# Reordering of the input-projection evacuations and weight splits around the log-sigmoid chain on ScalarE and VectorE

A Trainium2 kernel in raw Bass, reviewed for correctness before it was run.

## The reference

~~~python
import math
import jax, jax.numpy as jnp
from jax import lax
import numpy as np
D_MODEL = 1024
BATCH = 1
SEQ = 1024
DEPTH = 1
DEC_BATCH = 1
DEC_SEQ = 64
PAST_LEN = 2048
CHUNK = 64
HEAD_DIM = 64
SWA_HEADS = 8
SWA_KV_HEADS = 2
SWA_GROUP = SWA_HEADS // SWA_KV_HEADS
WINDOW = 128
WIN_CHUNKS = WINDOW // CHUNK
BAND = (WIN_CHUNKS + 1) * CHUNK
FOX_HEADS = 8
FOX_BLOCK = 128
N_BUCKETS = 32
MAX_DISTANCE = 128
D_FF = -(-8 * D_MODEL // (3 * 256)) * 256
EPS = 1e-6
NEG = -1e30
SCALE = HEAD_DIM ** -0.5
FORGET_BIAS = 3.0
QA_W = SWA_HEADS * HEAD_DIM
KVA_W = SWA_KV_HEADS * HEAD_DIM
FOX_W = FOX_HEADS * HEAD_DIM
F_OFF = QA_W + 2 * KVA_W + 3 * FOX_W
N_IN = F_OFF + FOX_HEADS + 2 * D_MODEL
kernel_name = 'hybrid_swa_sink_fox_stream_step'
def rmsnorm(x, g):
    xf = x.astype(jnp.float32)
    xf = xf * lax.rsqrt(jnp.mean(xf * xf, axis=-1, keepdims=True) + EPS)
    return (xf * g.astype(jnp.float32)).astype(x.dtype)
def t5_bucket(rel):
    half = N_BUCKETS // 2
    max_exact = half // 2
    ret = jnp.where(rel > 0, half, 0)
    n = jnp.abs(rel)
    nf = jnp.maximum(n, 1).astype(jnp.float32)
    large = max_exact + (jnp.log(nf / max_exact) / math.log(MAX_DISTANCE / max_exact)
                         * (half - max_exact)).astype(jnp.int32)
    large = jnp.minimum(large, half - 1)
    return ret + jnp.where(n < max_exact, n, large)
def t5_bias(rel_table, rel):
    b = rel_table[t5_bucket(rel)].astype(jnp.float32)
    b = b.reshape(rel.shape[0], rel.shape[1], SWA_KV_HEADS, SWA_GROUP)
    return jnp.transpose(b, (2, 3, 0, 1))
def in_proj(h, w_in, b_in):
    B, T, _ = h.shape
    z = jnp.einsum('btd,dn->btn', h, w_in) + b_in
    splits = [QA_W, QA_W + KVA_W, QA_W + 2 * KVA_W, QA_W + 2 * KVA_W + FOX_W,
              QA_W + 2 * KVA_W + 2 * FOX_W, F_OFF, F_OFF + FOX_HEADS, F_OFF + FOX_HEADS + D_MODEL]
    qa, ka, va, qb, kb, vb, fl, ga, gb = jnp.split(z, splits, axis=-1)
    qa = qa.reshape(B, T, SWA_KV_HEADS, SWA_GROUP, HEAD_DIM)
    ka = ka.reshape(B, T, SWA_KV_HEADS, HEAD_DIM)
    va = va.reshape(B, T, SWA_KV_HEADS, HEAD_DIM)
    qb = qb.reshape(B, T, FOX_HEADS, HEAD_DIM)
    kb = kb.reshape(B, T, FOX_HEADS, HEAD_DIM)
    vb = vb.reshape(B, T, FOX_HEADS, HEAD_DIM)
    lf = jax.nn.log_sigmoid(fl.astype(jnp.float32))
    return qa, ka, va, qb, kb, vb, lf, ga, gb
def sink_attention(q, k, v, bias, mask, sink):
    s = jnp.einsum('nqkgd,nskd->nkgqs', q, k).astype(jnp.float32) * SCALE + bias
    s = jnp.where(mask, s, NEG)
    sk = sink.astype(jnp.float32).reshape(SWA_KV_HEADS, SWA_GROUP)[None, :, :, None, None]
    m = jnp.maximum(jnp.max(s, axis=-1, keepdims=True), sk)
    p = jnp.exp(s - m)
    p = p / (jnp.sum(p, axis=-1, keepdims=True) + jnp.exp(sk - m))
    return jnp.einsum('nkgqs,nskd->nqkgd', p.astype(v.dtype), v)
def fox_attend(q, k, v, cq, ck, q_pos, k_pos):
    s = jnp.einsum('bqhd,bshd->bhqs', q, k).astype(jnp.float32) * SCALE
    s = s + jnp.transpose(cq, (0, 2, 1))[..., :, None] - jnp.transpose(ck, (0, 2, 1))[..., None, :]
    s = jnp.where(k_pos[None, :] <= q_pos[:, None], s, NEG)
    p = jax.nn.softmax(s, axis=-1)
    return jnp.einsum('bhqs,bshd->bqhd', p.astype(v.dtype), v)
def merge_and_ffn(x, ya, yb, ga, gb, w_oa, w_ob, w_out, g_ffn, w_gu, w_down):
    ya_d = jnp.einsum('bte,ed->btd', ya, w_oa)
    yb_d = jnp.einsum('bte,ed->btd', yb, w_ob)
    merged = jax.nn.sigmoid(ga) * ya_d + jax.nn.sigmoid(gb) * yb_d
    x = x + jnp.einsum('btd,de->bte', merged, w_out)
    h = rmsnorm(x, g_ffn)
    a, u = jnp.split(jnp.einsum('btd,df->btf', h, w_gu), 2, axis=-1)
    return x + jnp.einsum('btf,fd->btd', jax.nn.silu(a) * u, w_down)
def layer_prompt(x, g_mix, w_in, b_in, rel_table, sink, w_oa, w_ob, w_out, g_ffn, w_gu, w_down):
    B, T, _ = x.shape
    nC = T // CHUNK
    h = rmsnorm(x, g_mix)
    qa, ka, va, qb, kb, vb, lf, ga, gb = in_proj(h, w_in, b_in)
    q = qa.reshape(B * nC, CHUNK, SWA_KV_HEADS, SWA_GROUP, HEAD_DIM)
    pad = ((0, 0), (WIN_CHUNKS * CHUNK, 0), (0, 0), (0, 0))
    kp = jnp.pad(ka, pad).reshape(B, nC + WIN_CHUNKS, CHUNK, SWA_KV_HEADS, HEAD_DIM)
    vp = jnp.pad(va, pad).reshape(B, nC + WIN_CHUNKS, CHUNK, SWA_KV_HEADS, HEAD_DIM)
    kband = jnp.concatenate([kp[:, i:i + nC] for i in range(WIN_CHUNKS + 1)], axis=2)
    vband = jnp.concatenate([vp[:, i:i + nC] for i in range(WIN_CHUNKS + 1)], axis=2)
    kband = kband.reshape(B * nC, BAND, SWA_KV_HEADS, HEAD_DIM)
    vband = vband.reshape(B * nC, BAND, SWA_KV_HEADS, HEAD_DIM)
    j = jnp.arange(BAND, dtype=jnp.int32)
    i = jnp.arange(CHUNK, dtype=jnp.int32)
    bias = t5_bias(rel_table, (j[None, :] - WIN_CHUNKS * CHUNK) - i[:, None])
    kvalid = (jnp.arange(nC, dtype=jnp.int32)[:, None] * CHUNK + j[None, :] - WIN_CHUNKS * CHUNK) >= 0
    mask = jnp.broadcast_to(kvalid[None], (B, nC, BAND)).reshape(B * nC, 1, 1, 1, BAND)
    ya = sink_attention(q, kband, vband, bias, mask, sink).reshape(B, T, QA_W)
    c = jnp.cumsum(lf, axis=1)
    k_pos = jnp.arange(T, dtype=jnp.int32)
    def fox_block(bi):
        start = bi * FOX_BLOCK
        qs = lax.dynamic_slice_in_dim(qb, start, FOX_BLOCK, axis=1)
        cq = lax.dynamic_slice_in_dim(c, start, FOX_BLOCK, axis=1)
        q_pos = start + jnp.arange(FOX_BLOCK, dtype=jnp.int32)
        return fox_attend(qs, kb, vb, cq, c, q_pos, k_pos)
    yb = lax.map(fox_block, jnp.arange(T // FOX_BLOCK, dtype=jnp.int32))
    yb = jnp.transpose(yb, (1, 0, 2, 3, 4)).reshape(B, T, FOX_W)
    x = merge_and_ffn(x, ya, yb, ga, gb, w_oa, w_ob, w_out, g_ffn, w_gu, w_down)
    state = (ka[:, T - WINDOW:], va[:, T - WINDOW:], kb, vb, lf.astype(x.dtype))
    return x, state
def layer_sample(x, ck_a, cv_a, ck_b, cv_b, clf_b, g_mix, w_in, b_in, rel_table, sink,
                 w_oa, w_ob, w_out, g_ffn, w_gu, w_down):
    Bd, Tn, _ = x.shape
    h = rmsnorm(x, g_mix)
    qa, ka, va, qb, kb, vb, lf, ga, gb = in_proj(h, w_in, b_in)
    q_pos = PAST_LEN + jnp.arange(Tn, dtype=jnp.int32)
    ka_all = jnp.concatenate([ck_a, ka], axis=1)
    va_all = jnp.concatenate([cv_a, va], axis=1)
    ka_pos = jnp.concatenate([PAST_LEN - WINDOW + jnp.arange(WINDOW, dtype=jnp.int32), q_pos])
    bias = t5_bias(rel_table, ka_pos[None, :] - q_pos[:, None])
    qc = q_pos // CHUNK
    kc = ka_pos // CHUNK
    mask = ((kc[None, :] <= qc[:, None]) & (kc[None, :] >= qc[:, None] - WIN_CHUNKS))[None, None, None]
    ya = sink_attention(qa, ka_all, va_all, bias, mask, sink).reshape(Bd, Tn, QA_W)
    kb_all = jnp.concatenate([ck_b, kb], axis=1)
    vb_all = jnp.concatenate([cv_b, vb], axis=1)
    c = jnp.cumsum(jnp.concatenate([clf_b.astype(jnp.float32), lf], axis=1), axis=1)
    kb_pos = jnp.arange(PAST_LEN + Tn, dtype=jnp.int32)
    yb = fox_attend(qb, kb_all, vb_all, c[:, PAST_LEN:], c, q_pos, kb_pos).reshape(Bd, Tn, FOX_W)
    x = merge_and_ffn(x, ya, yb, ga, gb, w_oa, w_ob, w_out, g_ffn, w_gu, w_down)
    state = (ka_all[:, Tn:], va_all[:, Tn:], kb, vb, lf.astype(x.dtype))
    return x, state
def setup_inputs(seed: int = 0) -> dict:
    key = jax.random.key(seed)
    ks = jax.random.split(key, 20)
    f32 = jnp.float32
    def nrm(k, shape, scale):
        return jax.random.normal(k, shape, f32) * scale
    x_prompt = nrm(ks[0], (BATCH, SEQ, D_MODEL), 1.0)
    x_sample = nrm(ks[1], (DEC_BATCH, DEC_SEQ, D_MODEL), 1.0)
    cache_swa_k = nrm(ks[2], (DEPTH, DEC_BATCH, WINDOW, SWA_KV_HEADS, HEAD_DIM), 1.0)
    cache_swa_v = nrm(ks[3], (DEPTH, DEC_BATCH, WINDOW, SWA_KV_HEADS, HEAD_DIM), 1.0)
    cache_fox_k = nrm(ks[4], (DEPTH, DEC_BATCH, PAST_LEN, FOX_HEADS, HEAD_DIM), 1.0)
    cache_fox_v = nrm(ks[5], (DEPTH, DEC_BATCH, PAST_LEN, FOX_HEADS, HEAD_DIM), 1.0)
    cache_fox_logf = jax.nn.log_sigmoid(FORGET_BIAS + nrm(ks[6], (DEPTH, DEC_BATCH, PAST_LEN, FOX_HEADS), 0.3))
    g_mix = 1.0 + nrm(ks[7], (DEPTH, D_MODEL), 0.02)
    w_in = nrm(ks[8], (DEPTH, D_MODEL, N_IN), D_MODEL ** -0.5)
    w_in = w_in.at[:, :, F_OFF:F_OFF + FOX_HEADS].multiply(0.1)
    b_in = nrm(ks[9], (DEPTH, N_IN), 0.02).at[:, F_OFF:F_OFF + FOX_HEADS].add(FORGET_BIAS)
    rel_bias = nrm(ks[10], (N_BUCKETS, SWA_HEADS), 0.1)
    sinks = nrm(ks[11], (DEPTH, SWA_HEADS), 0.5)
    w_oa = nrm(ks[12], (DEPTH, QA_W, D_MODEL), QA_W ** -0.5)
    w_ob = nrm(ks[13], (DEPTH, FOX_W, D_MODEL), FOX_W ** -0.5)
    w_out = nrm(ks[14], (DEPTH, D_MODEL, D_MODEL), D_MODEL ** -0.5)
    g_ffn = 1.0 + nrm(ks[15], (DEPTH, D_MODEL), 0.02)
    w_gu = nrm(ks[16], (DEPTH, D_MODEL, 2 * D_FF), D_MODEL ** -0.5)
    w_down = nrm(ks[17], (DEPTH, D_FF, D_MODEL), D_FF ** -0.5)
    g_final = 1.0 + nrm(ks[18], (D_MODEL,), 0.02)
    return {'x_prompt': x_prompt, 'x_sample': x_sample,
            'cache_swa_k': cache_swa_k, 'cache_swa_v': cache_swa_v,
            'cache_fox_k': cache_fox_k, 'cache_fox_v': cache_fox_v, 'cache_fox_logf': cache_fox_logf,
            'g_mix': g_mix, 'w_in': w_in, 'b_in': b_in, 'rel_bias': rel_bias, 'sinks': sinks,
            'w_oa': w_oa, 'w_ob': w_ob, 'w_out': w_out, 'g_ffn': g_ffn, 'w_gu': w_gu,
            'w_down': w_down, 'g_final': g_final}
def reference(x_prompt, x_sample, cache_swa_k, cache_swa_v, cache_fox_k, cache_fox_v, cache_fox_logf,
              g_mix, w_in, b_in, rel_bias, sinks, w_oa, w_ob, w_out, g_ffn, w_gu, w_down, g_final):
    xp = x_prompt
    xs = x_sample
    p_ak, p_av, p_bk, p_bv, p_lf = [], [], [], [], []
    s_ak, s_av, s_bk, s_bv, s_lf = [], [], [], [], []
    for l in range(DEPTH):
        xp, (ak, av, bk, bv, lf) = layer_prompt(
            xp, g_mix[l], w_in[l], b_in[l], rel_bias, sinks[l],
            w_oa[l], w_ob[l], w_out[l], g_ffn[l], w_gu[l], w_down[l])
        p_ak.append(ak); p_av.append(av); p_bk.append(bk); p_bv.append(bv); p_lf.append(lf)
        xs, (ak, av, bk, bv, lf) = layer_sample(
            xs, cache_swa_k[l], cache_swa_v[l], cache_fox_k[l], cache_fox_v[l], cache_fox_logf[l],
            g_mix[l], w_in[l], b_in[l], rel_bias, sinks[l],
            w_oa[l], w_ob[l], w_out[l], g_ffn[l], w_gu[l], w_down[l])
        s_ak.append(ak); s_av.append(av); s_bk.append(bk); s_bv.append(bv); s_lf.append(lf)
    y_prompt = rmsnorm(xp, g_final)
    y_sample = rmsnorm(xs, g_final)
    return (y_prompt, y_sample,
            jnp.stack(p_ak), jnp.stack(p_av), jnp.stack(p_bk), jnp.stack(p_bv), jnp.stack(p_lf),
            jnp.stack(s_ak), jnp.stack(s_av), jnp.stack(s_bk), jnp.stack(s_bv), jnp.stack(s_lf))
_drawn_inputs = setup_inputs
def setup_inputs(seed=0):
    import zlib
    import numpy as np
    out = dict(_drawn_inputs(seed))
    spreads = {}
    factors = {'cache_fox_logf': 64.0,
     'g_mix': 2.847,
     'rel_bias': 8.0,
     'sinks': 64.0,
     'g_ffn': 3.899,
     'g_final': 8.402}
    for name, (base, spread) in spreads.items():
        noise = np.random.default_rng([zlib.crc32(name.encode()), seed]).standard_normal(out[name].shape)
        drawn = base * np.exp(spread * noise) if base else spread * noise
        out[name] = __import__('jax').numpy.asarray(drawn.astype(out[name].dtype))
    for name, factor in factors.items():
        out[name] = (out[name] * factor).astype(out[name].dtype)
    return out
~~~

## The kernel before

This version passed the check below.

Parts that the change does not touch are left out, as marked.

~~~python
from contextlib import ExitStack
import concourse.bass as bass
from concourse import mybir
F32 = mybir.dt.float32
F32R = mybir.dt.float32r
ALU = mybir.AluOpType
ACT = mybir.ActivationFunctionType
AX_X = mybir.AxisListType.X
P = 128
D = 1024
KD = D // P
SEQ, DEC, PAST = 1024, 64, 2048
T = SEQ + DEC
NPT = SEQ // P
NT = NPT + 1
HD = 64
CHUNK, WINDOW = 64, 128
FF = 2816
NFF = FF // P
EPS = 1e-6
NEG = -1e30
LOWEST = -3e38
SCALE = HD ** -0.5
N_BUCKETS, MAX_DISTANCE = 32, 128
QA, KA, VA, QB, KB, VB = 0, 4, 5, 6, 10, 14
NZ = 18
F_OFF = NZ * P
GATE_A = F_OFF + 8
GATE_B = GATE_A + D
N_IN = GATE_B + D
THIRDS = [(0, 384), (384, 768), (768, T)]
GROUPS = [(0, 4, 0, 512, [(0, 512)]), (4, 5, 512, 576, [(0, 288), (288, 576)])]
REL = 384
BLOCKS = [(KA, KA * P), (VA, VA * P)]
# ... lines 35 to 40 left out
NB = len(BLOCKS)
B_QA, B_KB, B_VB, B_QB, B_GATE = 2, 6, 10, 14, 18
N_DENSE = 3 * NB
EARLY = 18
CH_G = [NB, NB + 82]
OFF_C, OFF_D, OFF_E, OFF_F = 0, 8, 16, 60
N_STREAM = 136
N_UNITS = 140
# ... lines 49 to 66 left out
def build_program(nc, x_prompt, x_sample, cache_swa_k, cache_swa_v, cache_fox_k, cache_fox_v, cache_fox_logf,
# ... lines 68 to 95 left out
    zg_d = nc.dram_tensor("zg_d", [NB, P, T], F32, kind="Internal").ap()
    ab_d = nc.dram_tensor("ab_d", [2, P, KD, T], F32, kind="Internal").ap()
    negc_d = nc.dram_tensor("negc_d", [8, T + PAST], F32, kind="Internal").ap()
    relrow_d = nc.dram_tensor("relrow_d", [8, REL], F32, kind="Internal").ap()
    with ExitStack() as ctx:
# ... lines 101 to 131 left out
        SPROB, PROBT, OTOK, OTH, OTL, STG = H0 + 104448, H0 + 112896, H0 + 121600, H0 + 122624, H0 + 126976, H0 + 131328
# ... lines 133 to 203 left out
        ps = ctx.enter_context(nc.psum_tensor("ps", [P, 8, 512], F32))
        sems = {}
        def sem(name):
            if name not in sems:
                sems[name] = ctx.enter_context(nc.semaphore(name))
# ... lines 209 to 642 left out
        def _(a):
# ... lines 644 to 657 left out
            def norm_hi(dst, R, tag, t, c0):
                for q in range(2):
                    a.wait_ge(sem("turned"), 2 * (turned[tag] + t) + q + 1)
                    nc.scalar.copy(dst[:, 4 * q:4 * q + 4, c0:c0 + R],
                                   ps[:, norm_bank(t, q), :].rearrange("p (k c) -> p k c", k=4)[:, :, 0:R]) \
                        .then_inc(sem("turned_hi"), 1)
            def square_a(t):
                R = rows_of(t)
                a.wait_ge(sem(f"xa_landed{t % 4}"), 16 * (t // 4 + 1))
                if t >= 2:
                    a.wait_ge(sem("turned"), 2 * (t - 1))
                norm_square(xa[0:R, t % 4, :], xn[0:R, t % 2, :], R, "a", t)
            def evac(p):
                n, s = block_of(p)
                c0, c1 = THIRDS[s]
                if s == 0 and n >= 4:
                    if is_saved(n - 2):
                        a.wait_ge(sem(f"zg_saved{n % 2}"), 16 * saves(n - 2))
                    if is_tok(n - 2):
                        a.wait_ge(misc_done, turn_index[("tok", n - 2, 2)] + 1)
                a.wait_ge(z_pe, p + 1)
                out = zkv[:, n, c0:c1] if n < 2 else stg[:, n % 2, c0:c1]
                col = BLOCKS[n][0]
                nc.scalar.activation(out, ps[:, bank_of(p), 0:c1 - c0], ACT.Identity, bias=bin_cols[:, col:col + 1]) \
                    .then_inc(z_evac, 1)
                if s == 2:
                    split_hi(n + 2, n % 2)
            def exp(n):
                u = units[n]
                R, W = u["rows"], u["width"]
                c = slice(n % 4, n % 4 + 1)
                a.wait_ge(m_ready, n + 1)
                if u["kind"] == "swa":
                    nc.scalar.activation(sinkexp[0:R, c], u["first"], ACT.Exp, bias=negm[0:R, c])
                probs = score_room(u)[:, 0:W]
                nc.scalar.activation(probs, probs, ACT.Exp, bias=negm[0:R, c], accum_out=rowsum[0:R, c]).then_inc(p_ready, 1)
            def turned_hi(ev):
                if ev[0] == "tok":
                    return
                a.wait_ge(misc_ready, turn_index[ev] + 1)
                if ev[0] == "ot":
                    u = units[ev[1]]
                    R, t, p = u["rows"], u["t"], u["pair"]
                    if p and t in (0, 4):
                        a.wait_ge(sem(f"ab_saved{t // 4}"), 32 * p)
                    ins = nc.scalar.copy(ot_hi[:, P * t:P * t + R], ps[:, 7, 0:R])
                elif ev[0] == "cache":
                    _, i, c = ev
                    for e in range(2):
                        rows = slice(64 * e, 64 * e + 64)
                        ins = nc.scalar.copy(ks[i % 2][rows, e, 512 * c:512 * c + 512], ps[rows, 7, :])
                else:
                    i = ev[1]
                    if i >= 2:
                        a.wait_ge(sem(f"abs_saved{i % 2}"), 64 * (i // 2))
                    ins = nc.scalar.copy(ots_hi[:, i % 2, :], ps[0:HD, 7, 0:P])
                ins.then_inc(misc_hi_done, 1)
            def stage_hi(what):
                kind, p = what[:2]
                if kind == "new":
                    i = p
                    a.wait_ge(sem("new_landed"), 128 * (i + 1))
                    if i:
                        a.wait_ge(s_ready, units[N_STREAM + i - 1]["piece1"])
                    nc.scalar.copy(ks[i % 2][:, :, PAST:], ks_new[:, :, :]).then_inc(new_hi_done, 1)
                    nc.scalar.mul(qs_hi[:, :, :], qs_raw[:, :, :], SCALE).then_inc(new_hi_done, 1)
                    return
                e, s = what[2], p % 2
                if kind == "k":
                    a.wait_ge(sem(f"k_landed{s}"), 64 * ((p - 4) // 2 + 1))
                    nc.scalar.copy(k_stack[s][:, e, :], kz[s][:, e, 0:SEQ]).then_inc(k_hi_done, 1)
                else:
                    a.wait_ge(sem(f"q_landed{s}"), 64 * (p // 2 + 1))
                    w = T if p < 4 else SEQ
                    if p >= 4:
                        a.wait_ge(k_lo_done, 2 * (p - 4) + 2)
                    nc.scalar.mul(q_hi[s][:, e, 0:w], qz[s][:, e, 0:w], SCALE).then_inc(q_hi_done, 1)
            square_a(0)
            for t in range(NT):
                norm_sqrt(rows_of(t), "a", t)
                if t + 1 < NT:
                    square_a(t + 1)
                if t >= 1:
                    norm_hi(h_hi, rows_of(t - 1), "a", t - 1, P * (t - 1))
                if t == 2 or t == 3:
                    split_hi(t - 2, t - 2)
                if t == 4:
                    a.wait_ge(small_landed, 16 * 8)
                    a.wait_ge(sem("wf_zero"), 1)
                    nc.scalar.copy(wf_s[:, :, 0:8], wf_raw[:, :, :]).then_inc(sem("wf_split"), 1)
                    a.wait_ge(sem("bin_ready"), 1)
                if t >= 6:
                    evac(t - 6)
            norm_hi(h_hi, rows_of(NT - 1), "a", NT - 1, P * (NT - 1))
            evac(3)
            a.wait_ge(consts_made, 3)
            nc.scalar.copy(ident_r[:, :], ident[:, :]).then_inc(sem("consts_act"), 1)
            nc.scalar.copy(causal_r[:, :], causal[:, :]).then_inc(sem("consts_act"), 1)
            for e in range(2):
                rows = slice(64 * e, 64 * e + 64)
                nc.scalar.copy(causal_s[rows, :], causal[rows, rows]).then_inc(sem("consts_act"), 1)
            evac(4)
            evac(5)
            a.wait_ge(sem("lf_step"), 1)
            nc.scalar.activation(expo[:, :], expo[:, :], ACT.Exp).then_inc(sem("lf_exp"), 1)
            a.wait_ge(sem("lf_step"), 2)
            nc.scalar.activation(logp[:, :], onep[:, :], ACT.Ln).then_inc(sem("lf_ln"), 1)
            a.wait_ge(z_evac, 6)
            for kv in range(2):
                rows = slice(64 * kv, 64 * kv + 64)
                nc.scalar.copy(ka_stack[rows, kv, 0:SEQ], zkv[rows, 0, 0:SEQ]).then_inc(sem("s_k_hi"), 1)
                nc.scalar.copy(ka_stack[rows, kv, SEQ + WINDOW:], zkv[rows, 0, SEQ:T]).then_inc(sem("s_k_hi"), 1)
            for p in range(6, 9):
                evac(p)
            a.wait_ge(sem("s_prep_pe"), 4)
            for kv in range(2):
                rows = slice(64 * kv, 64 * kv + 64)
                nc.scalar.copy(ka_stack[rows, kv, SEQ:SEQ + WINDOW], ps[rows, 7, 0:P]).then_inc(sem("s_k_hi"), 1)
            for p in range(9, 12):
                evac(p)
            stage_hi(("q", 0, 0))
            evac(12)
            stage_hi(("q", 0, 1))
            evac(13)
            evac(14)
            evac(15)
            exp(0)
            evac(16)
            for n in range(N_STREAM):
                if n + 1 < N_STREAM:
                    exp(n + 1)
                p = piece_at(n - 1)
                if p is not None:
                    evac(p)
                empty_groups(a, nc.scalar.copy, 0, units[n])
                for ev in turns_at[n]:
                    turned_hi(ev)
                for what in splits_at[n]:
                    stage_hi(what)
            exp(N_STREAM)
            evac(86)
            turned_hi(("ot", N_STREAM - 1))
            for s in range(4):
                d = 87 + 4 * s
                empty_groups(a, nc.scalar.copy, 0, units[N_STREAM + s])
                if s < 3:
                    turned_hi(("cache", s + 1, 0))
                evac(d)
                if s < 3:
                    turned_hi(("cache", s + 1, 1))
                    turned_hi(("cache", s + 1, 2))
                evac(d + 1)
                if s < 3:
                    turned_hi(("cache", s + 1, 3))
                turned_hi(("ots", s))
                if s < 3:
                    stage_hi(("new", s + 1))
                evac(d + 2)
                if s < 3:
                    exp(N_STREAM + s + 1)
                    evac(d + 3)
            for g, (t0, nt, tok0, ntok, slices) in enumerate(GROUPS):
                b = CH_G[g]
                r = rooms[g]
                x1, silu, act, as_hi, h2_hi = r["x1"], r["silu"], r["act"], r["as_hi"], r["h2_hi"]
                def gates(j):
                    a.wait_ge(sem(f"g_landed{g}{j % 2}"), 16 * (j // 2 + 1))
                    g_in = r[f"g_in{j % 2}"]
                    nc.scalar.activation(g_in[:, :, :], g_in[:, :, :], ACT.Sigmoid).then_inc(sem(f"gate{g}"), 1)
                def merged_hi(j):
                    a.wait_ge(sem(f"c{g}_sum"), j + 1)
                    nc.scalar.copy(r["mg_hi"][:, j, 0:ntok], r["tmp_b"][:, 0:ntok]).then_inc(sem(f"c{g}_hi"), 1)
                gates(0)
                for j in range(KD):
                    if g or j:
                        split_hi(b + j + 1, (j + 1) % 2)
                    if j:
                        merged_hi(j - 1)
                    if g == 1 and j < 2:
                        final_norm(range(0, 2) if j == 0 else range(2, GROUPS[0][1]))
                    if j + 1 < KD:
                        gates(j + 1)
                merged_hi(KD - 1)
                for half in range(2):
                    with a.Fori(0, 2) as i:
                        for q in range(2):
                            split_hi(b + OFF_D + 4 * half + 2 * i + q + 1, (q + 1) % 2)
                tag = f"d{g}"
                def square_d(t):
                    R = rows_of(t0 + t)
                    a.wait_ge(sem(f"{tag}_x1"), nt + t + 1)
                    if t >= 2:
                        a.wait_ge(sem("turned"), 2 * (turned[tag] + t - 1))
                    norm_square(x1[0:R, t, :], yn[0:R, t % 2, :], R, tag, t)
                if g == 1:
                    for parity in range(2):
                        a.wait_ge(sem(f"y_stored0{parity}"), 16 * ((GROUPS[0][1] + 1 - parity) // 2))
                square_d(0)
                for t in range(nt):
                    norm_sqrt(rows_of(t0 + t), tag, t)
                    if t + 1 < nt:
                        square_d(t + 1)
                    if t >= 1:
                        norm_hi(h2_hi, rows_of(t0 + t - 1), tag, t - 1, P * (t - 1))
                norm_hi(h2_hi, rows_of(t0 + nt - 1), tag, nt - 1, P * (nt - 1))
                def e_block(f, n, par, first):
                    split_hi(n + 1, 1)
                    split_hi(n + 2, 0)
                    if not first:
                        a.wait_ge(sem(f"e{g}_act"), len(slices) * (f - 1))
                    for s, (c0, c1) in enumerate(slices):
                        nc.scalar.activation(silu[:, par, c0:c1], ps[:, 4 * par + s, 0:c1 - c0], ACT.Silu) \
                            .then_inc(sem(f"e{g}_silu"), 1)
                for q in range(2):
                    e_block(q, b + OFF_E + 2 * q, q, True)
                with a.Fori(1, NFF // 2) as i:
                    for q in range(2):
                        e_block(2 * i + q, b + OFF_E + 4 * i + 2 * q, q, False)
                def act_hi(m, kt, par, first):
# ... lines 877 to 893 left out
                def final_norm(tiles, g=g, t0=t0, nt=nt, x1=x1):
                    tag = f"y{g}"
                    def square_y(t):
                        R = rows_of(t0 + t)
# ... lines 898 to 910 left out
        def _(v):
            def split_lo(n, slot):
                v.wait_ge(w_hi_done, n + 1)
                nc.vector.tensor_tensor(w_lo[:, slot, :], w_raw[:, slot, :], w_hi[:, slot, :].bitcast(F32), ALU.subtract) \
# ... lines 915 to 938 left out
            def scores(n):
                u = units[n]
                R = u["rows"]
# ... lines 942 to 957 left out
                v.wait_ge(part_done, u["piece1"])
                nc.vector.tensor_reduce(negm[0:R, n % 4:n % 4 + 1], maxpart[0:R, n % 4, 0:len(u["pieces"])], AX_X,
                                        ALU.max, negate=True).then_inc(m_ready, 1)
            chain = [0]
            def chained(ins):
                chain[0] += 1
                ins.then_inc(sem("o_self"), 1)
                v.wait_ge(sem("o_self"), chain[0])
            def normalise(n):
                u = units[n]
                R, e, tl = u["rows"], u["e"], u["slot"]
                c = slice(n % 4, n % 4 + 1)
                v.wait_ge(p_ready, n + 1)
                if u["kind"] == "swa":
                    chained(nc.vector.tensor_tensor(rowsum[0:R, c], rowsum[0:R, c], sinkexp[0:R, c], ALU.add))
                chained(nc.vector.reciprocal(rinv[0:R, c], rowsum[0:R, c]))
                v.wait_ge(o_ready, n + 1)
                if u["kind"] == "new":
                    for h in range(2):
                        rows = slice(64 * h, 64 * h + 64)
                        ins = nc.vector.tensor_scalar(o_tok[rows, tl, 0:HD], ps[rows, 6, HD * h:HD * h + HD], rinv[rows, c],
                                                      None, ALU.mult)
                else:
                    ins = nc.vector.tensor_scalar(o_tok[0:R, tl, HD * e:HD * e + HD], ps[0:R, 6, 0:HD], rinv[0:R, c], None,
                                                  ALU.mult)
                ins.then_inc(o_evac, 1)
            def turned_lo(ev):
                if ev[0] == "tok":
                    _, n, part = ev
                    v.wait_ge(misc_ready, turn_index[ev] + 1)
                    if n > B_KB:
                        v.wait_ge(sem(f"tok_stored_{'abs'[part]}"), 16 * (n - B_KB))
                    if part < 2:
                        ins = nc.vector.tensor_copy(tokst[:, 4 * part:4 * part + 4, :], ps[:, 7, :].rearrange("p (t c) -> p t c", t=4))
                    else:
                        ins = nc.vector.tensor_copy(tokst[0:DEC, NPT, :], ps[0:DEC, 7, 0:P])
                    ins.then_inc(misc_done, 1)
                    return
                v.wait_ge(misc_hi_done, hi_index[ev] + 1)
                if ev[0] == "ot":
                    u = units[ev[1]]
                    R, t, p = u["rows"], u["t"], u["pair"]
                    if p and t in (0, 4):
                        v.wait_ge(sem(f"ab_saved{t // 4}"), 32 * p)
                    cols = slice(P * t, P * t + R)
                    ins = nc.vector.tensor_tensor(ot_lo[:, cols], ps[:, 7, 0:R], ot_hi[:, cols].bitcast(F32), ALU.subtract)
                elif ev[0] == "cache":
                    _, i, c = ev
                    for e in range(2):
                        ins = stack_lo(ks[i % 2], lambda rows, cc: ps[rows, 7, cc], e, slice(512 * c, 512 * c + 512), slice(0, 512))
                else:
                    i = ev[1]
                    ins = nc.vector.tensor_tensor(ots_lo[:, i % 2, :], ps[0:HD, 7, 0:P], ots_hi[:, i % 2, :].bitcast(F32), ALU.subtract)
                ins.then_inc(misc_done, 1)
            def stage_lo(what):
                kind, p = what[:2]
                upper = slice(64, 128)
                if kind == "new":
                    i = p
                    v.wait_ge(new_hi_done, 2 * i + 1)
                    nc.vector.tensor_tensor(ks[i % 2][upper, :, PAST:], ks_new[upper, :, :], ks[i % 2][upper, :, PAST:].bitcast(F32),
                                            ALU.subtract).then_inc(new_lo_done, 1)
                    v.wait_ge(new_hi_done, 2 * i + 2)
                    scaled_rest(qs_lo[:, :, :], qs_raw[:, :, :], qs_hi[:, :, :]).then_inc(new_lo_done, 1)
                    return
                e, s = what[2], p % 2
                if kind == "k":
                    v.wait_ge(k_hi_done, 2 * (p - 4) + e + 1)
                    nc.vector.tensor_tensor(k_stack[s][upper, e, :], kz[s][upper, e, 0:SEQ], k_stack[s][upper, e, :].bitcast(F32),
                                            ALU.subtract).then_inc(k_lo_done, 1)
                else:
                    v.wait_ge(q_hi_done, 2 * p + e + 1)
                    w = T if p < 4 else SEQ
                    scaled_rest(q_lo[s][:, e, 0:w], qz[s][:, e, 0:w], q_hi[s][:, e, 0:w]).then_inc(q_lo_done, 1)
            nc.vector.memset(one[:, :], 1.0).then_inc(sem("dve_fill"), 1)
            nc.vector.memset(wf_s[:, :, :].bitcast(F32), 0.0).then_inc(sem("wf_zero"), 1)
            norm_recip(P, "a", 0)
            v.wait_ge(gmix_landed, 16)
            for t in range(NT):
                R = rows_of(t)
                norm_scale(xn[0:R, t % 2, :], xa[0:R, t % 4, :], gmix_row, R, "a", t)
                if t + 1 < NT:
                    norm_recip(rows_of(t + 1), "a", t + 1)
                if t >= 1:
                    norm_lo(h_lo, h_hi, rows_of(t - 1), "a", t - 1, P * (t - 1))
                if t == 2 or t == 3:
                    split_lo(t - 2, t - 2)
                if t == 2:
                    v.wait_ge(sem("setup_pe"), 2)
                    nc.vector.tensor_copy(relrow[:, :], ps[0:8, 0, 0:REL]).then_inc(sem("relrow_ready"), 1)
                    nc.vector.tensor_copy(bin_cols[:, :], ps[:, 1, 0:34]).then_inc(sem("bin_ready"), 1)
                if t == 4:
                    v.wait_ge(sem("wf_split"), 1)
                    nc.vector.tensor_tensor(wf_s[:, :, 32:40], wf_raw[:, :, :], wf_s[:, :, 0:8].bitcast(F32), ALU.subtract) \
                        .then_inc(sem("wf_split"), 1)
            norm_lo(h_lo, h_hi, rows_of(NT - 1), "a", NT - 1, P * (NT - 1))
            for s, (c0, c1) in enumerate(THIRDS):
                v.wait_ge(sem("f_pe"), s + 1)
                nc.vector.tensor_copy(logp[:, c0:c1], ps[32:40, 4 + s, 0:c1 - c0]).then_inc(sem("f_part"), 1)
                v.wait_ge(sem("f_part"), s + 1)
                nc.vector.scalar_tensor_tensor(out=logit[:, c0:c1], in0=ps[0:8, 4 + s, 0:c1 - c0], scalar=bf_col[:, :],
                                               in1=logp[:, c0:c1], op0=ALU.add, op1=ALU.add).then_inc(sem("f_evac"), 1)
            v.wait_ge(sem("f_evac"), 3)
            nc.vector.scalar_tensor_tensor(out=expo[:, :], in0=logit[:, :], scalar=-1.0, in1=logit[:, :],
                                           op0=ALU.mult, op1=ALU.min).then_inc(sem("lf_step"), 1)
            v.wait_ge(sem("lf_exp"), 1)
            nc.vector.tensor_scalar(onep[:, :], expo[:, :], 1.0, None, ALU.add).then_inc(sem("lf_step"), 1)
            v.wait_ge(sem("lf_step"), 2)
            nc.vector.scalar_tensor_tensor(out=expo[:, :], in0=onep[:, :], scalar=1.0, in1=expo[:, :],
                                           op0=ALU.subtract, op1=ALU.subtract).then_inc(sem("lf_step"), 1)
            v.wait_ge(sem("lf_step"), 3)
            v.wait_ge(sem("lf_ln"), 1)
            nc.vector.tensor_tensor(logp[:, :], logp[:, :], expo[:, :], ALU.subtract).then_inc(sem("lf_step"), 1)
            v.wait_ge(sem("lf_step"), 4)
            nc.vector.scalar_tensor_tensor(out=lf_row[:, :], in0=logit[:, :], scalar=0.0, in1=logp[:, :],
                                           op0=ALU.min, op1=ALU.subtract).then_inc(sem("lf_ready"), 1)
            split_lo(2, 0)
            split_lo(3, 1)
            for n in range(4):
                v.wait_ge(sem("clf_pe"), n + 1)
                nc.vector.tensor_scalar(neglf[:, SEQ + 512 * n:SEQ + 512 * n + 512], ps[0:8, 4 + n, :], -1.0, None, ALU.mult) \
                    .then_inc(sem("neglf_made"), 1)
            v.wait_ge(sem("lf_ready"), 1)
            nc.vector.tensor_scalar(neglf[:, 0:SEQ], lf_row[:, 0:SEQ], -1.0, None, ALU.mult).then_inc(sem("neglf_made"), 1)
            nc.vector.tensor_scalar(neglf[:, SEQ + PAST:], lf_row[:, SEQ:T], -1.0, None, ALU.mult).then_inc(sem("neglf_made"), 1)
            v.wait_ge(sem("neglf_made"), 6)
            v.wait_ge(sem("dve_fill"), 1)
            for c0, c1 in ((0, SEQ), (SEQ, SEQ + PAST + DEC)):
                nc.vector.tensor_tensor_scan(neglf[:, c0:c1], one[0:8, :].broadcast_to([8, c1 - c0]), neglf[:, c0:c1],
                                             0.0, ALU.mult, ALU.add).then_inc(sem("scan"), 1)
            v.wait_ge(sem("scan"), 2)
            nc.vector.tensor_copy(rinv[0:8, 0:1], neglf[:, SEQ + PAST + DEC - 1:]).then_inc(sem("negc_ready"), 1)
            v.wait_ge(sem("negc_ready"), 1)
            nc.vector.tensor_scalar(neglf[:, SEQ:], neglf[:, SEQ:], rinv[0:8, 0:1], None, ALU.subtract) \
                .then_inc(sem("negc_ready"), 1)
            v.wait_ge(sem("lf_tok_pe"), 1)
            nc.vector.tensor_copy(lf_tok[:, 0:NPT * 8], ps[:, 4, 0:NPT * 8])
            nc.vector.tensor_copy(lf_tok[0:DEC, NPT * 8:], ps[0:DEC, 4, NPT * 8:NT * 8]).then_inc(sem("lf_tok_ready"), 1)
            for q in range(4):
                v.wait_ge(sem("bias_pe"), q + 1)
                nc.vector.tensor_copy(bias[:, 2 * q:2 * q + 2, :],
                                      ps[:, 5 + q % 3, :].rearrange("p (h j) -> p h j", h=2)).then_inc(sem("bias_evac"), 1)
            v.wait_ge(sem("bias_evac"), 4)
            nc.vector.memset(bias[0:CHUNK, :, WINDOW + CHUNK:256], NEG).then_inc(sem("bias_evac"), 1)
            nc.vector.memset(bias[CHUNK:P, :, 0:CHUNK], NEG).then_inc(sem("bias_evac"), 1)
            for kv in range(2):
                for n, (cols, src) in enumerate(((slice(0, SEQ), slice(0, SEQ)), (slice(SEQ + WINDOW, T + WINDOW), slice(SEQ, T)))):
                    v.wait_ge(sem("s_k_hi"), 2 * kv + n + 1)
                    stack_lo(ka_stack, lambda rows, cc: zkv[rows, 0, cc], kv, cols, src).then_inc(sem("s_k_lo"), 1)
            split_lo(4, 0)
            for q in range(2):
                v.wait_ge(sem("s_prep_pe"), q + 1)
                nc.vector.tensor_copy(va_tok[:, 4 * q:4 * q + 4, :], ps[:, 4 + q, :].rearrange("p (t c) -> p t c", t=4)) \
                    .then_inc(sem("s_prep_evac"), 1)
            v.wait_ge(sem("s_prep_pe"), 3)
            nc.vector.tensor_copy(va_tok[0:DEC, NPT + 1, :], ps[0:DEC, 6, 0:P])
            nc.vector.tensor_copy(ka_out[0:DEC, 1, :], ps[0:DEC, 6, P:2 * P])
            nc.vector.tensor_copy(ka_out[:, 0, :], ps[:, 6, 2 * P:3 * P]).then_inc(sem("s_prep_evac"), 1)
            for kv in range(2):
                v.wait_ge(sem("s_k_hi"), 5 + kv)
                stack_lo(ka_stack, lambda rows, cc: ps[rows, 7, cc], kv, slice(SEQ, SEQ + WINDOW), slice(0, P)) \
                    .then_inc(sem("s_k_lo"), 1)
            split_lo(5, 1)
            stage_lo(("q", 0, 0))
            stage_lo(("q", 0, 1))
            split_lo(6, 0)
            v.wait_ge(sem("bias_evac"), 6)
            v.wait_ge(sem("kv_stored"), 16 * 8)
            scores(0)
            scores(1)
            for n in range(N_STREAM):
                empty_groups(v, nc.vector.tensor_copy, 1, units[n])
                if n + 2 < N_STREAM:
                    scores(n + 2)
                for ev in turns_at[n]:
                    turned_lo(ev)
                for what in splits_at[n]:
                    stage_lo(what)
                p = piece_at(n - 1)
                if p is not None and p % 3 == 2:
                    split_lo(p // 3 + 2, p // 3 % 2)
                if n >= 1:
                    normalise(n - 1)
                if n == pair_start(7) + 1:
                    v.wait_ge(o_ready, pair_start(7))
                    nc.vector.memset(qs_raw[:, :, :], 0.0).then_inc(sem("qs_zero"), 1)
            normalise(N_STREAM - 1)
            scores(N_STREAM)
            split_lo(30, 0)
            turned_lo(("ot", N_STREAM - 1))
            for s in range(4):
                d = 87 + 4 * s
                empty_groups(v, nc.vector.tensor_copy, 1, units[N_STREAM + s])
                if s < 3:
                    turned_lo(("cache", s + 1, 0))
                if d % 3 == 2:
                    split_lo(d // 3 + 2, d // 3 % 2)
                if s < 3:
                    turned_lo(("cache", s + 1, 1))
                normalise(N_STREAM + s)
                if s < 3:
                    turned_lo(("cache", s + 1, 2))
                if (d + 1) % 3 == 2:
                    split_lo((d + 1) // 3 + 2, (d + 1) // 3 % 2)
                if s < 3:
                    turned_lo(("cache", s + 1, 3))
                turned_lo(("ots", s))
                if s < 3:
                    stage_lo(("new", s + 1))
                if (d + 2) % 3 == 2:
                    split_lo((d + 2) // 3 + 2, (d + 2) // 3 % 2)
                if s < 3:
                    scores(N_STREAM + s + 1)
                    if (d + 3) % 3 == 2:
                        split_lo((d + 3) // 3 + 2, (d + 3) // 3 % 2)
            for g, (t0, nt, tok0, ntok, slices) in enumerate(GROUPS):
                b = CH_G[g]
                r = rooms[g]
                x1, silu, act, as_hi, as_lo, h2_hi, h2_lo = (r[k] for k in ("x1", "silu", "act", "as_hi", "as_lo", "h2_hi", "h2_lo"))
                tmp_a, tmp_b = r["tmp_a"], r["tmp_b"]
                ns = len(slices)
                def times_gate(out, j, which):
                    for s, (c0, c1) in enumerate(slices):
# ... lines 1181 to 1186 left out
                for j in range(KD):
                    if g or j:
                        split_lo(b + j + 1, (j + 1) % 2)
                    if j:
                        merged_lo(j - 1)
# ... lines 1192 to 1205 left out
                def residual(half, done, name):
                    v.wait_ge(w_used, done - NB)
                    for t in range(nt):
                        R = rows_of(t0 + t)
# ... lines 1210 to 1212 left out
                for q in range(3):
                    split_lo(b + OFF_D + q + 1, (q + 1) % 2)
                split_lo(b + OFF_D + 4, 0)
                split_lo(b + OFF_D + 5, 1)
                v.wait_ge(sem(f"x1_landed{g}"), 16 * nt)
                residual(0, b + OFF_D + 4, f"d{g}_x1")
                for q in range(5, 8):
                    split_lo(b + OFF_D + q + 1, (q + 1) % 2)
                residual(1, b + OFF_D + 8, f"d{g}_x1")
                tag = f"d{g}"
                norm_recip(rows_of(t0), tag, 0)
                v.wait_ge(sem("grow_landed"), 32)
                for t in range(nt):
                    R = rows_of(t0 + t)
# ... lines 1227 to 1232 left out
                def finish_ff(f, n, par):
                    v.wait_ge(w_used, n + 2 - NB)
                    v.wait_ge(sem(f"e{g}_silu"), ns * (f + 1))
                    for s, (c0, c1) in enumerate(slices):
                        dst = act[:, bass.ds(f, 1), c0:c1]
                        nc.vector.tensor_tensor(dst, ps[:, 4 * par + 2 + s, 0:c1 - c0], silu[:, par, c0:c1], ALU.mult) \
                            .then_inc(sem(f"e{g}_act"), 1)
                split_lo(b + OFF_E + 1, 1)
                split_lo(b + OFF_E + 2, 0)
                split_lo(b + OFF_E + 3, 1)
                finish_ff(0, b + OFF_E, 0)
                split_lo(b + OFF_E + 4, 0)
                with v.Fori(1, NFF // 2) as i:
                    n = b + OFF_E + 4 * i
                    split_lo(n + 1, 1)
                    finish_ff(2 * i - 1, n - 2, 1)
                    split_lo(n + 2, 0)
                    split_lo(n + 3, 1)
                    finish_ff(2 * i, n, 0)
                    split_lo(n + 4, 0)
                finish_ff(NFF - 1, b + OFF_F - 2, 1)
                def act_lo(m, kt, par):
# ... lines 1255 to 1259 left out
                for half in range(2):
                    n0 = b + OFF_F + 11 * half
                    with v.Fori(0, 5) as i:
                        for q in range(2):
                            split_lo(n0 + 2 * i + q + 1, (half + q + 1) % 2)
                            act_lo(11 * half + 2 * i + q + 1, 4 * i + 2 * q + 2, (half + q + 1) % 2)
                    if not (g == 1 and half == 1):
                        split_lo(n0 + 11, (half + 1) % 2)
                    if half == 0:
                        act_lo(11, 0, 1)
                    residual(half, n0 + 11, f"f{g}_evac")
                def final_norm(tiles, g=g, t0=t0, nt=nt, x1=x1):
                    tag = f"y{g}"
                    for t in tiles:
                        if t == 0:
                            norm_recip(rows_of(t0), tag, 0)
                        R = rows_of(t0 + t)
# ... lines 1277 to 1282 left out
        def _(pe):
# ... lines 1284 to 1316 left out
            def scores(n):
                u = units[n]
                R = u["rows"]
# ... lines 1320 to 1341 left out
            def turn(n):
# ... lines 1343 to 1345 left out
                for g in range(u["group0"], u["group1"]):
# ... lines 1347 to 1349 left out
                    for blk in range(b0, min(b0 + 4, nb)):
                        K = u["v"][blk].shape[0]
# ... lines 1352 to 1354 left out
            def outputs(n):
# ... lines 1356 to 1370 left out
                for blk, val in enumerate(u["v"]):
                    K = val.shape[0]
# ... lines 1373 to 1375 left out
            def turn_one(ev):
# ... lines 1377 to 1379 left out
                if ev[0] == "ot":
                    u = units[ev[1]]
                    R = u["rows"]
# ... lines 1383 to 1447 left out
            for t in range(NT):
                R = rows_of(t)
# ... lines 1450 to 1513 left out
            for g, (t0, nt, tok0, ntok, slices) in enumerate(GROUPS):
# ... lines 1515 to 1534 left out
                def token_products(slot, half, first, last_k, l_hi, l_lo, k_of):
                    hi, lo = v2(w_hi, slot), v2(w_lo, slot)
                    for q in range(2):
                        for t in range(nt):
                            R = rows_of(t0 + t)
# ... lines 1540 to 1585 left out
_INS = ['x_prompt', 'x_sample', 'cache_swa_k', 'cache_swa_v', 'cache_fox_k', 'cache_fox_v', 'cache_fox_logf',
        'g_mix', 'w_in', 'b_in', 'rel_bias', 'sinks', 'w_oa', 'w_ob', 'w_out', 'g_ffn', 'w_gu', 'w_down', 'g_final']
_OUTS = [(1, 1024, 1024), (1, 64, 1024), (1, 1, 128, 2, 64), (1, 1, 128, 2, 64), (1, 1, 1024, 8, 64), (1, 1, 1024, 8, 64),
# ... lines 1589 to 1596 left out
def kernel(**inputs):
# ... lines 1598 to 1603 left out
    for name in _INS:
        a = _np.ascontiguousarray(inputs[name])
        arrays[f"in_{name}_dram"] = a
        args.append(nc.dram_tensor(f"in_{name}_dram", a.shape, _mybir.dt.from_np(a.dtype), kind="ExternalInput").ap())
    arrays["in_onehot_dram"] = bucket_onehot()
    args.append(nc.dram_tensor("in_onehot_dram", (N_BUCKETS, REL), _mybir.dt.float32, kind="ExternalInput").ap())
    for i, shape in enumerate(_OUTS):
        args.append(nc.dram_tensor(f"out_{i}_dram", shape, _mybir.dt.float32, kind="ExternalOutput").ap())
# ... lines 1612 to 1615 left out
~~~

## The change

The log-sigmoid chain bounces between VectorE and ScalarE, and block 2 of the input projection could not start until it was over because its low weight half was made afterwards. The change makes `split_lo(2, 0)` and `split_lo(3, 1)` while VectorE would be waiting for the Exp, so TensorE can start block 2 early. ScalarE evacuates piece 6 in the gap between Exp and Ln, and pieces 7 and 8 keep their old place. No arithmetic, buffer or semaphore value is altered.

~~~diff
--- before.py
+++ after.py
@@ -759,17 +759,18 @@
             evac(4)
             evac(5)
             a.wait_ge(sem("lf_step"), 1)
             nc.scalar.activation(expo[:, :], expo[:, :], ACT.Exp).then_inc(sem("lf_exp"), 1)
+            evac(6)
             a.wait_ge(sem("lf_step"), 2)
             nc.scalar.activation(logp[:, :], onep[:, :], ACT.Ln).then_inc(sem("lf_ln"), 1)
             a.wait_ge(z_evac, 6)
             for kv in range(2):
                 rows = slice(64 * kv, 64 * kv + 64)
                 nc.scalar.copy(ka_stack[rows, kv, 0:SEQ], zkv[rows, 0, 0:SEQ]).then_inc(sem("s_k_hi"), 1)
                 nc.scalar.copy(ka_stack[rows, kv, SEQ + WINDOW:], zkv[rows, 0, SEQ:T]).then_inc(sem("s_k_hi"), 1)
-            for p in range(6, 9):
-                evac(p)
+            evac(7)
+            evac(8)
             a.wait_ge(sem("s_prep_pe"), 4)
             for kv in range(2):
                 rows = slice(64 * kv, 64 * kv + 64)
                 nc.scalar.copy(ka_stack[rows, kv, SEQ:SEQ + WINDOW], ps[rows, 7, 0:P]).then_inc(sem("s_k_hi"), 1)
@@ -1059,8 +1060,10 @@
                                                in1=logp[:, c0:c1], op0=ALU.add, op1=ALU.add).then_inc(sem("f_evac"), 1)
             v.wait_ge(sem("f_evac"), 3)
             nc.vector.scalar_tensor_tensor(out=expo[:, :], in0=logit[:, :], scalar=-1.0, in1=logit[:, :],
                                            op0=ALU.mult, op1=ALU.min).then_inc(sem("lf_step"), 1)
+            split_lo(2, 0)
+            split_lo(3, 1)
             v.wait_ge(sem("lf_exp"), 1)
             nc.vector.tensor_scalar(onep[:, :], expo[:, :], 1.0, None, ALU.add).then_inc(sem("lf_step"), 1)
             v.wait_ge(sem("lf_step"), 2)
             nc.vector.scalar_tensor_tensor(out=expo[:, :], in0=onep[:, :], scalar=1.0, in1=expo[:, :],
@@ -1070,10 +1073,8 @@
             nc.vector.tensor_tensor(logp[:, :], logp[:, :], expo[:, :], ALU.subtract).then_inc(sem("lf_step"), 1)
             v.wait_ge(sem("lf_step"), 4)
             nc.vector.scalar_tensor_tensor(out=lf_row[:, :], in0=logit[:, :], scalar=0.0, in1=logp[:, :],
                                            op0=ALU.min, op1=ALU.subtract).then_inc(sem("lf_ready"), 1)
-            split_lo(2, 0)
-            split_lo(3, 1)
             for n in range(4):
                 v.wait_ge(sem("clf_pe"), n + 1)
                 nc.vector.tensor_scalar(neglf[:, SEQ + 512 * n:SEQ + 512 * n + 512], ps[0:8, 4 + n, :], -1.0, None, ALU.mult) \
                     .then_inc(sem("neglf_made"), 1)
~~~

## The check

The check is the build for the chip, then a run in the instruction-level simulator with its race detector on. The run must end, and the outputs must be finite and agree with the reference within bounds. The ways it can end:

A. it passes
B. a data race: two accesses to the same memory (SBUF, PSUM or DRAM) that nothing orders, a PSUM bank conflict among them
C. a semaphore race: a wait that different increments can meet, or an increment or clear that is not ordered with a wait and can change what the wait sees
D. deadlock or hang: instructions wait on each other for ever, whether the build finds the cycle, the simulator stops, or the run times out
E. NaN or inf turns up in an output or on the way
F. wrong values: finite, but they differ from the reference by more than the check allows
G. a read of memory that was never written or still holds another tile's data, or an access out of bounds
H. the build refuses the kernel: no space, an operand or instruction that the hardware rules do not allow, or a check of the builder such as low-precision accumulation
I. the chip stops the program with an error

## The review, before the run

**Deadlock, the main risk.** ScalarE now runs `evac(5)`, Exp, `evac(6)`, Ln. `evac(6)` waits `z_pe >= 7`, so Ln, and with it `lf_ready`, now depends on TensorE finishing piece 6.

- Piece 6 needs block 2's low half, `split_lo(2, 0)`. In the old VectorE order this came after `lf_ready`, so moving `evac(6)` alone would have closed a cycle. The new order puts the split after `lf_step` 1 and before `v.wait_ge(sem("lf_exp"), 1)`, which opens it.
- `split_lo(2)` and `split_lo(3)` wait `w_hi_done >= 3` and `>= 4`. Those come from the `split_hi(n + 2, n % 2)` calls in the `s == 2` evacuations of blocks 0 and 1, both within `evac(0..5)`. All six precede ScalarE's wait on `lf_step` 1.
- The first six pieces cannot be in plain block order. `evac(2)` runs at `t == 8`, before the last `norm_hi`, so it cannot be a final third. Any interleaving within the six keeps the point above.
- The remaining cycle would need TensorE to wait on `lf_ready` or `neglf_made` before piece 6, for instance with the `lf_tok_pe` transposes placed first. That TensorE code is not shown. VectorE consumes `lf_tok_pe` only after four clf evacuations and two scans, which suggests it comes later. The clf products reuse banks 4 to 7 and need only `f_evac` 3, which is already met.

**Weight slots.** `split_lo(2, 0)` overwrites `w_lo` slot 0. `w_hi_done >= 3` follows an evacuation that waited on `z_pe` for block 0's last piece, so TensorE has finished with the slot. Slot 1 follows the same way from block 1. The splits still run 2, 3, 4, so counts and order on the low-half semaphore hold.

**SBUF reuse.** `evac(6)` writes `stg[:, 0, 0:384]`. Previously it was ordered after the whole chain, through VectorE order, the low-half signal, TensorE and `z_pe`. That indirect edge is gone: the write may now overlap the uses of `onep`, `expo` and `logp`. This is a race only if `STG` (8704 bytes from H0 + 131328) shares addresses with one of those rows of 4352 bytes, or with `logit` or `lf_row`, which the chain's last step reads and writes. The tensor placements are not shown. `STG` lies just past the 4352 bytes at `OTL`, and it goes live as soon as block 2 is evacuated, so sharing would be an odd choice. `xa` and `xn` are finished with by then in either order.

**PSUM.** The forget products in banks 4 to 6 are read before `lf_step` 1, hence still before `split_lo(2)`. The clf reads follow the split in both versions. VectorE has no PSUM access between the old and new positions, so no bank guard is lost. Piece 6 keeps its own bank wait on TensorE.

**Semaphore counts.**
- `lf_step` still goes 1, 2, 3, 4 on VectorE alone, and `lf_exp` and `lf_ln` rise once each.
- `a.wait_ge(z_evac, 6)` is now reached after seven increments have been issued. All come from ScalarE in order, so 6 still means pieces 0 to 5 have landed in `zkv`, which is what the `ka_stack` copies read.
- `evac(6)` has `n == 2` and `s == 0`, so it skips the `n >= 4` reuse waits and calls no `split_hi`. `split_hi(4, 0)` stays in `evac(8)`.
- Each of pieces 6, 7 and 8 is evacuated exactly once.

**Same-engine hazards.** The splits touch only `w_raw`, `w_hi` and `w_lo`. The chain keeps every wait between dependent steps, and `onep` still reads `expo` behind `lf_exp`.

**Numerics and build.** The operations and operands are the same. An Identity activation between Exp and Ln changes no value.

The least trusted place is `evac(6)` ahead of `a.wait_ge(sem("lf_step"), 2)`. It needs TensorE to reach piece 6 without the chain's result, and `stg` to be disjoint from the chain's rows. The visible code supports both without proving them.

Chances: A 0.70, B 0.10, C 0.02, D 0.13, E 0.01, F 0.02, G 0.01, H 0.005, I 0.005.

Forecast: A.

## The result

The version passed the check. It also gave the right result on a Trainium2 chip.

## An earlier try

An earlier version of this change deadlocked:

~~~text
DeadlockException: Deadlock detected!
simulate(): machine quiescent with 24 timeline(s) still parked — deadlock:
  core 0 I-1019: parked on SemWait { wait: SyncWait { sync_type: semaphore, id: 179, ant_name: Some("negc_ready"), wait_mode: sem_ge_imm, wait_value: Some(2), wait_reg: None }, receive_overhead_ns: 8 }
  core 0 I-1333: parked on SemWait { wait: SyncWait { sync_type: semaphore, id: 105, ant_name: Some("z_pe"), wait_mode: sem_ge_imm, wait_value: Some(7), wait_reg: None }, receive_overhead_ns: 8 }
  core 0 I-1335: parked on DeviceAcquire { device: Engine { engine: Activation, component: WAIT_STAGE }, role: OTHER, parts: DeviceParts { mask: 65535, mode: 0 } }
  core 0 I-1337: parked on DeviceAcquire { device: Engine { engine: Activation, component: WAIT_STAGE }, role: OTHER, parts: DeviceParts { mask: 65535, mode: 0 } }
  core 0 I-1338: parked on DeviceAcquire { device: Engine { engine: Activation, component: WAIT_STAGE }, role: OTHER, parts: DeviceParts { mask: 65535, mode: 0 } }
  core 0 I-1339: parked on DeviceAcquire { device: Engine { engine: Activation, component: WAIT_STAGE }, role: OTHER, parts: DeviceParts { mask: 65535, mode: 0 } }
[cut]
~~~

From that version to this one:

~~~diff
--- before.py
+++ after.py
@@ -1055,31 +1055,31 @@
             for s, (c0, c1) in enumerate(THIRDS):
                 v.wait_ge(sem("f_pe"), s + 1)
                 nc.vector.tensor_copy(logp[:, c0:c1], ps[32:40, 4 + s, 0:c1 - c0]).then_inc(sem("f_part"), 1)
                 v.wait_ge(sem("f_part"), s + 1)
                 nc.vector.scalar_tensor_tensor(out=logit[:, c0:c1], in0=ps[0:8, 4 + s, 0:c1 - c0], scalar=bf_col[:, :],
                                                in1=logp[:, c0:c1], op0=ALU.add, op1=ALU.add).then_inc(sem("f_evac"), 1)
             v.wait_ge(sem("f_evac"), 3)
             nc.vector.scalar_tensor_tensor(out=expo[:, :], in0=logit[:, :], scalar=-1.0, in1=logit[:, :],
                                            op0=ALU.mult, op1=ALU.min).then_inc(sem("lf_step"), 1)
+            split_lo(2, 0)
+            split_lo(3, 1)
             v.wait_ge(sem("lf_exp"), 1)
             nc.vector.tensor_scalar(onep[:, :], expo[:, :], 1.0, None, ALU.add).then_inc(sem("lf_step"), 1)
             v.wait_ge(sem("lf_step"), 2)
             nc.vector.scalar_tensor_tensor(out=expo[:, :], in0=onep[:, :], scalar=1.0, in1=expo[:, :],
                                            op0=ALU.subtract, op1=ALU.subtract).then_inc(sem("lf_step"), 1)
             v.wait_ge(sem("lf_step"), 3)
             v.wait_ge(sem("lf_ln"), 1)
             nc.vector.tensor_tensor(logp[:, :], logp[:, :], expo[:, :], ALU.subtract).then_inc(sem("lf_step"), 1)
             v.wait_ge(sem("lf_step"), 4)
             nc.vector.scalar_tensor_tensor(out=lf_row[:, :], in0=logit[:, :], scalar=0.0, in1=logp[:, :],
                                            op0=ALU.min, op1=ALU.subtract).then_inc(sem("lf_ready"), 1)
-            split_lo(2, 0)
-            split_lo(3, 1)
             for n in range(4):
                 v.wait_ge(sem("clf_pe"), n + 1)
                 nc.vector.tensor_scalar(neglf[:, SEQ + 512 * n:SEQ + 512 * n + 512], ps[0:8, 4 + n, :], -1.0, None, ALU.mult) \
                     .then_inc(sem("neglf_made"), 1)
             v.wait_ge(sem("lf_ready"), 1)
             nc.vector.tensor_scalar(neglf[:, 0:SEQ], lf_row[:, 0:SEQ], -1.0, None, ALU.mult).then_inc(sem("neglf_made"), 1)
             nc.vector.tensor_scalar(neglf[:, SEQ + PAST:], lf_row[:, SEQ:T], -1.0, None, ALU.mult).then_inc(sem("neglf_made"), 1)
             v.wait_ge(sem("neglf_made"), 6)
             v.wait_ge(sem("dve_fill"), 1)
~~~

## Which parts matter

Each of these was run through the same check:

- the change without its part at lines 763 to 763 (from `a.wait_ge(sem("lf_step"), 2)`) of the kernel before: read memory that it had not written, or went out of bounds ("RuntimeError: Attempt to read data for sbuf tensor stg_104 (id: 61) accessed memory that's partially uninitialized")
- the change without its part at lines 770 to 771 (from `for p in range(6, 9):`) of the kernel before: failed with a data race ("RaceCondition: Single-core race (core 0) / WRITE(stg_104) without proper synchronization with prior op WRITE(stg_104) which is Activation instruction #53, but this WRITE is only synchronized with Activation instructions through #52. / Prior Instruction I-1333 : ACT Activation wait:S[z_pe]>=7 out=[dt.float32@stg_104_set:[[2176, 128], [1, 384]]] in=[dt.float32@ps_set+1024:[[4096, 128], [1, 384]], dt.float32@bin_cols_53_set:[[34, 128], [1, 1]], 1, 0] func=ActivationFunctionType.Identity  update:S[z_evac]++1")
- the change without its part at lines 1063 to 1063 (from `v.wait_ge(sem("lf_exp"), 1)`) of the kernel before: deadlocked ("DeadlockException: Deadlock detected! / simulate(): machine quiescent with 22 timeline(s) still parked — deadlock: /   core 0 I-1019: parked on SemWait { wait: SyncWait { sync_type: semaphore, id: 179, ant_name: Some("negc_ready"), wait_mode: sem_ge_imm, wait_value: Some(2), wait_reg: None }, receive_overhead_ns: 8 }")

## Why

The change makes Ln depend on TensorE finishing piece 6. ScalarE issues Exp, then `evac(6)` with its `a.wait_ge(z_pe, p + 1)`, that is `z_pe >= 7`, then `a.wait_ge(sem("lf_step"), 2)` and Ln. VectorE's wait for Ln may therefore not stand before the work on VectorE that TensorE needs for piece 6.

**The cycle, as the earlier try had it.**
- ScalarE, in code order: Exp, `evac(6)`, Ln with its increment of `lf_ln`.
- VectorE, in code order: `onep` after `lf_exp`, the next step, `v.wait_ge(sem("lf_ln"), 1)`, two more steps, and only then `split_lo(2, 0)`.
- ScalarE stands at `evac(6)`, before Ln. The tool shows I-1333 parked on `z_pe` with `wait_value: Some(7)` and Activation instructions queued behind it.
- VectorE can then get no further than the `lf_ln` wait, so the low half of block 2 is never made. That TensorE needs this half before piece 6 is inferred, since that code is left out above.

The only difference from that try to this version is the place of the two splits, so their place decides.

**Why the new place is free.** `split_lo(2, 0)` waits `w_hi_done >= 3` and `split_lo(3, 1)` waits for 4. The matching `split_hi(n + 2, n % 2)` calls sit in the `s == 2` evacuations of blocks 0 and 1. These blocks are pieces 0 to 5, which agrees with `a.wait_ge(z_evac, 6)` standing before the reads of `zkv`. All six are issued before ScalarE waits on `lf_step` 1. VectorE therefore passes both splits without needing `evac(6)` or Ln, and then goes on to `onep`. By the code, any place between the first `lf_step` instruction and the `lf_ln` wait would also break this cycle (not run).

**Each piece exactly once.**
- With the `evac(6)` line left out, `stg` was read partly unwritten. Piece 6 had then been evacuated nowhere.
- With the old loop `range(6, 9)` kept, `evac(6)` ran twice, and the detector reported two writes of `stg` with no order between them. By the code `z_evac` would also run one ahead from there.
- With the inserted splits left out, the program deadlocked. That run has no `split_lo(2, 0)` or `split_lo(3, 1)` at all, because the old ones are gone too. It shows that the splits are needed; the earlier try shows that their old place does not serve.

**Counts.** `a.wait_ge(z_evac, 6)` now follows seven increments. They all come from ScalarE in order, so the value 6 still covers pieces 0 to 5. `lf_step` still rises 1 to 4 on VectorE alone.

**Memory.** The race report shows piece 6 reading `ps` from element 1024 of a partition, which is bank 2. The forget products are in banks 4 to 6. Its output starts at column 0 of `stg`, slot 0, which fits block 2, third 0. The write to `stg` may now overlap the chain in time. The pass with the race detector on reports no conflict between them.

**Not settled.** The placements of `logit`, `expo`, `onep` and `logp` beside `STG`, and TensorE's order of work around piece 6, are left out above. The pass vouches for them without showing the lines. No timing is shown, so whether the change saves time is open.

## On a chip

Here a chip run exists and gave the right result, which closes for that run what a simulator pass would leave open, such as other engine timings around `evac(6)`; how many runs it was is not shown. By the Trainium skill's page "ScalarE: Activation LUTs", cheap functions are filler in every table set, so the Identity evacuation between Exp and Ln should need no table of its own. The table loads themselves are not shown.

## The review in hindsight

The forecast was right. The deciding step was to put the two engines' orders side by side. The review saw that Ln now depends on piece 6, and that "moving `evac(6)` alone would have closed a cycle". It then checked that the splits' own waits, `w_hi_done >= 3` and `>= 4`, are met by evacuations issued before ScalarE waits on `lf_step` 1. The earlier try is the very cycle it described, and the parked `z_pe` wait for 7 fits it.

It also checked that pieces 6, 7 and 8 are each evacuated once and that the splits keep their order. The runs with a part left out show what happens when piece 6 is missed or done twice, and when the two splits are missing; a changed order of the splits was not run.

It kept two doubts open, TensorE's order before piece 6 and the address of `STG`, and said that the visible code did not prove them. What decides both lies in lines left out above, and the pass answers them. No real flaw stands out.

## What to carry to other kernels

When a wait on another engine is moved into a chain that bounces between two engines, list what that wait needs and check that no producer stands, on its own engine, behind a wait for something issued after the moved wait. The earlier try failed because one producer, the weight split, still stood behind the wait for Ln. When work is hoisted out of a loop, count that each item is still done exactly once: leaving it out gave an uninitialised read here, and doing it twice gave a write race on a single engine.
